# A change to a kernel

A Trainium2 kernel in raw Bass. Each change is traced through the code before it is run; then its result is given, and at the end why.

## The inputs

From the reference program:

~~~python
D_MODEL = 1024
BATCH = 1
SEQ = 512
DEPTH = 2
DEC_BATCH = 8
DEC_SEQ = 4
PAST_LEN = 4096
PAGE_SIZE = 128
HG_HEADS = 4
HG_DK = 128
HG_DV = 128
GLA_HEADS = 4
GLA_DK = 64
GLA_DV = 128
GLA_RANK = 16
GLA_GATE_NORM = 16.0
ML_HEADS = 4
ML_DK = 128
ML_DV = 128
N_BRANCH = 3
BRANCH_W = 512
D_FF = 2816
CHUNK = 64
EPS = 1e-6
NEG_BIG = -1e30
_SPLIT_SIZES = (
    HG_HEADS * HG_DK, HG_HEADS * HG_DK, HG_HEADS * HG_DV, HG_HEADS * HG_DV,
    GLA_HEADS * GLA_DK, GLA_HEADS * GLA_DK, GLA_HEADS * GLA_DV, GLA_HEADS * GLA_DV,
    GLA_RANK,
    ML_HEADS * ML_DK, ML_HEADS * ML_DK, ML_HEADS * ML_DV, ML_HEADS * ML_DV,
    ML_HEADS, ML_HEADS,
    N_BRANCH * D_MODEL,
)
D_IN = int(sum(_SPLIT_SIZES))
_SPLIT_IDX = [int(v) for v in np.cumsum(_SPLIT_SIZES)[:-1]]
kernel_name = "hybrid_hgrn2_gla_mlstm_macaron_step"
_drawn_inputs = setup_inputs
def setup_inputs(seed: int = 0) -> dict:
    key = jax.random.key(seed)
    ks = jax.random.split(key, 32)
    nrm = lambda k, shape, scale: jax.random.normal(k, shape, jnp.float32) * scale
    gain = lambda k, shape: 1.0 + nrm(k, shape, 0.02)
    hd = (DEPTH, DEC_BATCH)
    return {
        "x_prompt": nrm(ks[0], (BATCH, SEQ, D_MODEL), 1.0),
        "x_sample": nrm(ks[1], (DEC_BATCH, DEC_SEQ, D_MODEL), 1.0),
        "state_hgrn": nrm(ks[2], hd + (HG_HEADS, HG_DK, HG_DV), 0.5),
        "state_gla": nrm(ks[3], hd + (GLA_HEADS, GLA_DK, GLA_DV), 1.0),
        "state_mlstm_C": nrm(ks[4], hd + (ML_HEADS, ML_DK, ML_DV), 0.5),
        "state_mlstm_n": nrm(ks[5], hd + (ML_HEADS, ML_DK), 0.5),
        "state_mlstm_m": nrm(ks[6], hd + (ML_HEADS,), 1.0),
        "ffn1_norm": gain(ks[7], (DEPTH, D_MODEL)),
        "ffn1_w_up": nrm(ks[8], (DEPTH, D_MODEL, 2 * D_FF), D_MODEL ** -0.5),
        "ffn1_w_down": nrm(ks[9], (DEPTH, D_FF, D_MODEL), D_FF ** -0.5),
        "mix_norm": gain(ks[10], (DEPTH, D_MODEL)),
        "w_in": nrm(ks[11], (DEPTH, D_MODEL, D_IN), D_MODEL ** -0.5),
        "hgrn_lb_raw": nrm(ks[12], (DEPTH, HG_HEADS * HG_DK), 0.1),
        "hgrn_out_norm": gain(ks[13], (DEPTH, HG_DV)),
        "gla_w_gate_lr": nrm(ks[14], (DEPTH, GLA_RANK, GLA_HEADS * GLA_DK), GLA_RANK ** -0.5),
        "gla_b_gate": nrm(ks[15], (DEPTH, GLA_HEADS * GLA_DK), 0.1),
        "gla_out_norm": gain(ks[16], (DEPTH, GLA_DV)),
        "mlstm_b_i": nrm(ks[17], (DEPTH, ML_HEADS), 0.1),
        "mlstm_b_f": jnp.linspace(3.0, 6.0, ML_HEADS, dtype=jnp.float32)[None, :] + nrm(ks[18], (DEPTH, ML_HEADS), 0.1),
        "mlstm_out_norm": gain(ks[19], (DEPTH, ML_DV)),
        "w_branch": nrm(ks[20], (DEPTH, N_BRANCH, BRANCH_W, D_MODEL), BRANCH_W ** -0.5),
        "w_out": nrm(ks[21], (DEPTH, D_MODEL, D_MODEL), D_MODEL ** -0.5),
        "ffn2_norm": gain(ks[22], (DEPTH, D_MODEL)),
        "ffn2_w_up": nrm(ks[23], (DEPTH, D_MODEL, 2 * D_FF), D_MODEL ** -0.5),
        "ffn2_w_down": nrm(ks[24], (DEPTH, D_FF, D_MODEL), D_FF ** -0.5),
        "final_norm": gain(ks[25], (D_MODEL,)),
    }
def setup_inputs(seed=0):
    import zlib
    import numpy as np
    out = dict(_drawn_inputs(seed))
    spreads = {}
    factors = {'ffn1_norm': 2.777,
     'hgrn_out_norm': 17.89,
     'gla_out_norm': 20.216,
     'mlstm_out_norm': 23.489,
     'ffn2_norm': 5.245,
     'final_norm': 7.84}
    for name, (base, spread) in spreads.items():
        noise = np.random.default_rng([zlib.crc32(name.encode()), seed]).standard_normal(out[name].shape)
        drawn = base * np.exp(spread * noise) if base else spread * noise
        out[name] = jnp.asarray(drawn.astype(out[name].dtype))
    for name, factor in factors.items():
        out[name] = (out[name] * factor).astype(out[name].dtype)
    return out
~~~

## The kernel

This version passes the check below. Parts that the changes do not touch are left out, as marked.

~~~python
import itertools
import numpy as np
from contextlib import ExitStack
import concourse.bass as bass
from concourse import mybir
F32, F32R, U8 = mybir.dt.float32, mybir.dt.float32r, mybir.dt.uint8
ALU = mybir.AluOpType
ACT = mybir.ActivationFunctionType
P = 128
D_MODEL, D_FF, DEPTH = 1024, 2816, 2
SEQ, DEC_B, DEC_T = 512, 8, 4
SMP = DEC_B * DEC_T
TOK = SEQ + SMP
HALF = TOK // 2
KT = D_MODEL // P
HEADS, CH = 4, 128
# ... lines 17 to 20 left out
ROOT_EPS = 1e-3 * (P // 32) ** 0.5
# ... lines 22 to 62 left out
P_HN, P_BG, P_BI, P_BF, P_LR = 24, 27, 29, 30, 31
NPAR = P_LR + 256
C_ID, C_DIAG, C_NEG = 0, 128, 256
C_NEGS = C_NEG + 128
C_SEL = C_NEGS + 32
# ... lines 68 to 85 left out
    parts = []
# ... lines 87 to 158 left out
class Chain:
    def __init__(self, eng, sem):
        self.eng, self.sem, self.base, self.n = eng, sem, ONE, 0
    def did(self, ins):
        ins.then_inc(self.sem, 1)
        self.n += 1
    def sync(self):
        self.eng.wait_ge(self.sem, self.base + self.n)
    def link(self, ins):
        self.did(ins)
        self.sync()
def build(nc, wst, xT, par_d, lb_d, const_d, lvm_d, fg_d, st_h, st_g, st_c, st_n, st_m,
          yT, p_h, p_g, p_c, p_n, s_h, s_g, s_c, s_n, s_m, x_keep):
    ctx = ExitStack()
    with ctx:
        top = [(nc.sbuf_base + 31) // 32 * 32]
        def sb(name, shape, dt=F32, at=None):
            size = 1 if dt == U8 else 4
            for d in shape[1:]:
                size *= d
            if at is None:
                at = top[0]
                top[0] += (size + 31) // 32 * 32
            return nc.alloc_sbuf_tensor_at(name, shape, dt, offset=at), at
        X, X_at = sb("X", [P, KT, TOK])
        Hh, _ = sb("Hh", [P, KT, TOK], F32R)
        Hl, _ = sb("Hl", [P, KT, TOK], F32R)
        raw, _ = sb("raw", [P, RAW, 1024])
        Wh, _ = sb("Wh", [P, RING, 1024], F32R)
        Wl, _ = sb("Wl", [P, RING, 1024], F32R)
        const, const_at = sb("const", [P, C_SEL])
        selr, _ = sb("selr", [P, 2 * HEADS], F32R, const_at + (C_DIAG + 40) * 4)
        ones, _ = sb("ones", [P, P])
        par, _ = sb("par", [P, NPAR])
        parL, _ = sb("parL", [P, DEPTH, 31])
        lvm, _ = sb("lvm", [P, LEVELS * P], U8)
        lbs, _ = sb("lbs", [P, DEPTH, 4], at=const_at + (C_DIAG + 48) * 4)
        lbc, _ = sb("lbc", [P, 8], at=const_at + (C_DIAG + 56) * 4)
        lbt, _ = sb("lbt", [P, 24], at=const_at + (C_DIAG + 64) * 4)
        bmask, _ = sb("bmask", [P, DEC_B], at=const_at + (C_DIAG + 88) * 4)
# ... lines 199 to 205 stand in the diff
        osb, _ = sb("osb", [P, P], at=tmp_at + 4 * TOK * 4 + DEC_B * (SMP + DEC_T) * 4)
        dec, _ = sb("dec", [P, HEADS, NCH])
        decs, _ = sb("decs", [P, HEADS, DEC_B])
        wrow, _ = sb("wrow", [P, TOK])
# ... lines 210 to 216 stand in the diff
        nO, _ = sb("nO", [P, SMP + HEADS])
        nOt, _ = sb("nOt", [SMP + HEADS, P], at=nst_at)
        m0, _ = sb("m0", [HEADS, DEC_B])
        mO, _ = sb("mO", [HEADS, 1 + DEC_B])
        mch, _ = sb("mch", [HEADS, 1 + NCH])
        arena = top[0]
        setA, a_at = sb("setA", [P, 16, TOK])
        setB, b_at = sb("setB", [P, 16, TOK])
# ... lines 225 to 232 stand in the diff
        rows, _ = sb("rows", [P, 6, TOK], at=gates_at)
        row_hi, _ = sb("row_hi", [P, TOK], F32R, gates_at + 2 * TOK * 4)
        glr, _ = sb("glr", [16, TOK], at=gates_at + 6 * TOK * 4)
# ... lines 236 to 239 left out
        Mh, _ = sb("Mh", [P, KT, TOK], F32R, b_at)
        Ml, _ = sb("Ml", [P, KT, TOK], F32R, b_at + KT * TOK * 4)
        pair, _ = sb("pair", [P, 4, 512], at=vts_at)
        Sh, _ = sb("Sh", [P, 7, 512], F32R, kbuf_at)
        Sl, _ = sb("Sl", [P, 7, 512], F32R, kbuf_at + 7 * 512 * 4)
        wsum, _ = sb("wsum", [P, 3, 512], at=kbuf_at + 14 * 512 * 4)
        assert gates_at + KT * TOK * 4 == kbuf_at + 17 * 512 * 4
        hx_at = X_at + KT * TOK * 4
        gained, _ = sb("gained", [P, KT, TOK], at=hx_at)
# ... lines 249 to 251 left out
        tx, _ = sb("tx", [P, 2, FF_BLOCK, TOK], at=f1)
# ... lines 253 to 257 left out
        KB = [kbuf[:, :, :], R1[1][:, 2:4, :], R1[2]]
        KTOK = [R1[0], R1[1][:, 0:2, :], kbuf[:, :, :]]
        OB = [R1[0], kbuf[:, :, :], kbuf[:, :, :]]
        OH = [oh[0], oh[1], oh[0]]
        OL = [olo[0], olo[1], olo[0]]
        dps = [ctx.enter_context(nc.psum_tensor(f"dense{i}", [P, 2, 512], F32)) for i in range(2)]
        SA = ctx.enter_context(nc.psum_tensor("SA", [P, 2, 512], F32))
        SB = ctx.enter_context(nc.psum_tensor("SB", [P, 2, 512], F32))
        def sem(name):
            return ctx.enter_context(nc.semaphore(name))
# ... lines 268 to 311 left out
        den_sq, num_sq = sem("den_sq"), sem("num_sq")
        h_rs, h_of, h_hi, h_lo = sem("h_rs"), sem("h_of"), sem("h_hi"), sem("h_lo")
        br_sig = sem("br_sig")
# ... lines 315 to 325 stand in the diff
            return ap.rearrange("p (a b) -> p a b", a=2)
        def f32(ap):
            return ap.bitcast(F32)
        def kt(br, h):
            return h // 2 if br == 1 else h
# ... lines 331 to 546 left out
        def _(pe):
            def dense(p, t, ring, slot, use, hi, lo, k0, nk, first=None, part=None, opens=None, last=1, ks=None,
# ... lines 549 to 551 left out
                for k in ks or (range(nk) if part is None else range(part * nk // 2, (part + 1) * nk // 2)):
# ... lines 553 to 557 left out
                    for n, (w, x) in enumerate(((Wh, hi), (Wh, lo), (Wl, hi))):
                        for a in range(2):
                            mm = pe.matmul(dps[slot][:, a, 0:HALF], w[:, ring, w0:w0 + 128],
# ... lines 561 to 565 left out
                if part != 0 and (ks is None or ks[-1] == nk - 1):
                    mm.then_inc(tile_done, last)
            def rms(n):
                last = n == 3 * DEPTH
                pe.wait_ge(ssq_ready, n + 1)
                for a in range(2):
                    mm = pe.matmul(SB[:, a, 0:HALF], ones[:, :], tmp[:, 3, a * HALF:(a + 1) * HALF],
                                   start=True, stop=not last)
                if last:
                    pe.wait_ge(sq_in, n * KT + KT)
                    for a in range(2):
                        mm = pe.matmul(SB[:, a, 0:HALF], ones[:, :], tmp[:, 5, a * HALF:(a + 1) * HALF],
                                       start=False, stop=True)
                mm.then_inc(rms_sum, 1)
            def ffn(L, t0, p0, norm_no, which):
                hi, lo = ((Hh, Hl), (Mh, Ml))[which]
# ... lines 582 to 586 left out
                def fast(i):
# ... lines 588 to 591 left out
                    for q, out, opens, copied, read, x in (
# ... lines 593 to 610 left out
                        for k in range(4):
                            for m, (w, xs) in enumerate(((Sh, x[0]), (Sh, x[1]), (Sl, x[0]))):
                                mm = pe.matmul(out, w[:, q, k * 128:(k + 1) * 128], xs[:, k, :],
                                               start=(opens and k == 0 and m == 0), stop=(k == 3 and m == 2),
                                               skip_group_check=True)
                        mm.then_inc(prod_done, 1)
# ... lines 617 to 650 left out
            def sample_products(br):
                for hh in range(HEADS):
                    mm = pe.matmul(SB[0:SMP, 0, hh * SMP:(hh + 1) * SMP], KB[br][:, kt(br, hh), SEQ:TOK],
                                   R0[br][:, hh, SEQ:TOK], start=True, stop=True)
                return mm
            def state_query(L, br, h, out):
                n = st_no(br, h)
                pe.wait_ge(st_in[n % 4], st_count(L, n))
                pe.sem_inc(step_began, 1)
                for b in range(DEC_B):
                    j = b % 4
                    pe.matmul(out[j * SMP:(j + 1) * SMP, :], qm[:, b * SMP:(b + 1) * SMP], sst[n][:, b, :],
# ... lines 663 to 671 stand in the diff
                kind, br, h = s
                no = L * NSTEPS + STEP_NO[s]
                pe.wait_ge(dve_step, ONE + no)
                pe.wait_ge(act_step, ONE + no)
                pe.sem_inc(step_began, 1)
                mm = None
                Q, K, V = R0[br], KB[br], R2[br]
                Tk, att_ = KTOK[br], att
                if kind == "rows":
# ... lines 681 to 683 left out
                    for i in range(2):
                        for a in range(2):
                            bank = (SA, SB)[i]
                            mm = pe.matmul(bank[:, a, 0:HALF], par[0:16, P_LR + i * 128:P_LR + (i + 1) * 128],
                                           glr[:, a * HALF:(a + 1) * HALF], start=True, stop=True)
                elif kind == "cols":
                    pe.wait_ge(row_x, L + 1)
                    pe.wait_ge(row_e, L + 1)
                    pe.sem_inc(step_began, 1)
                    for r, c0 in ((4, 0), (5, 32)):
# ... lines 694 to 700 stand in the diff
                elif kind == "v":
# ... lines 702 to 708 stand in the diff
                        for c in range(NCH):
                            cs = slice(c * CH, (c + 1) * CH)
                            mm = pe.matmul(SA[:, i, cs], K[:, kt(br, hh), cs], Q[:, hh, cs], start=True, stop=True)
                    if h == 0:
                        mm = sample_products(br)
                elif kind == "lv":
                    bs, hf = 1 << h, 1 << (h - 1)
                    for hh in range(0, HEADS, 2 if br == 1 else 1):
                        for c in range(NCH):
                            col = (hh % 2) * 256 + c * 64
                            if br == 1:
                                qs = Q[:, hh:hh + 2, c * CH:(c + 1) * CH].rearrange("p h (n b) -> p h n b", b=bs)
                                o = SA[:, hh // 2, :].rearrange("p (h n) -> p h n", h=2)
                                for s0 in range(0, CH, bs) if hf >= 32 else (0,):
                                    e, n = (s0 + hf, 1) if hf >= 32 else (CH, CH // bs)
                                    o0 = c * 64 + s0 // bs * hf
                                    mm = pe.matmul(o[s0:e, :, o0:o0 + n * hf].rearrange("p h (n b) -> p h n b", b=hf),
# ... lines 726 to 728 left out
                            if hf >= 32:
                                for s0 in range(0, CH, bs):
                                    o0 = col + s0 // bs * hf
                                    mm = pe.matmul(SA[s0:s0 + hf, hh // 2, o0:o0 + hf],
# ... lines 733 to 737 left out
                            mm = pe.matmul(SA[:, hh // 2, col:col + 64], K[:, kt(br, hh), c * CH:(c + 1) * CH],
                                           q, start=True, stop=True)
                    if h <= S_LEVELS:
                        mm = sample_products(br)
                elif kind == "a":
# ... lines 743 to 752 left out
                    mm = pe.matmul(SA[:, 0, :], s0, wparts[g0, 0:SEQ], start=True, stop=True)
                elif kind == "k":
                    nt = 2 if br == 1 else 4
                    for i in range(nt):
                        if h == 0:
                            for c in range(NCH):
# ... lines 759 to 765 stand in the diff
                    for hh in range(HEADS):
                        for c in range(NCH):
                            cs = slice(c * CH, (c + 1) * CH)
                            if br == 1:
                                e = 64 * (hh % 2)
                                mm = pe.matmul(SA[e:e + 64, hh // 2, cs], Tk[:, hh // 2, c * CH + e:c * CH + e + 64],
                                               V[:, hh, cs], start=True, stop=True)
                            else:
                                mm = pe.matmul((SA, SB)[hh // 2][:, hh % 2, cs], Tk[:, hh, cs], V[:, hh, cs],
                                               start=True, stop=True)
                elif kind == "un":
                    for hh in range(HEADS):
# ... lines 778 to 785 stand in the diff
                    heads = [(hh, slice(hh * SMP, (hh + 1) * SMP)) for hh in range(HEADS)]
                    for hh, g in heads:
                        pe.matmul(SA[g, 0, :], ones[:, 0:SMP], att[:, hh, 0:SEQ], start=True, stop=False,
                                  skip_group_check=True)
                    for c in range(1, NCH):
                        for hh, g in heads:
                            cs = slice(c * CH, (c + 1) * CH)
# ... lines 793 to 802 left out
                    for hh, g in heads:
                        mm = pe.matmul(SB[g, 1, 0:SMP], sel(2, hh), wrow[64:68, SEQ:TOK], start=True,
                                       stop=True)
                elif kind == "o":
                    for c in range(NCH):
                        cs = slice(c * CH, (c + 1) * CH)
                        pe.matmul(SA[:, 0, cs], V[:, h, cs], att[:, h, cs], start=True, stop=(c == 0))
                        if c:
                            ps = slice((c - 1) * CH, c * CH)
                            pe.matmul(SA[:, 0, cs], K[:, kt(br, h), ps], Q[:, h, cs], start=False, stop=True)
# ... lines 813 to 825 stand in the diff
                    if h < HEADS - 1:
                        mm = state_query(L, br, h + 1, SA[:, 0, HALF:HALF + P])
                mm.then_inc(pe_step, 1)
            def sel(q, h):
                return stack[32 * q:32 * q + 4, h:h + 1].to_broadcast([4, SMP])
# ... lines 831 to 858 left out
        def _(act):
# ... lines 860 to 864 left out
            def act_norm(n):
# ... lines 866 to 869 left out
                ch.link(act.activation(halves(tmp[:, 2, :]), SB[:, :, 0:HALF], ACT.Ln, bias=epsc[:, 0:1],
                                       scale=1.0 / D_MODEL))
                act.activation(tmp[:, 2, :], tmp[:, 2, :], ACT.Exp, scale=-0.5).then_inc(rs_ready, 1)
            def mix_norm(L):
                def hi(k):
                    act.wait_ge(norm_h, L * KT + (k + 1))
                    act.activation(Hh[:, k, :], tmp[:, k % 2, :], ACT.Copy).then_inc(norm_hi, 1)
# ... lines 877 to 883 left out
            def high(f, i, q):
# ... lines 885 to 888 left out
                act.activation(Sh[:, q, :], slot(q), ACT.Copy).then_inc(q_hi, 1)
# ... lines 890 to 892 left out
            def ffn(L, t0, norm_no, which):
# ... lines 894 to 896 left out
                def products(i, a, b, ahead=True):
# ... lines 898 to 902 left out
                    act.activation(tmp[:, 3, 0:HALF], SA[:, 0, 0:HALF], ACT.Copy).then_inc(prod_copy, 1)
# ... lines 904 to 908 left out
                    act.activation(tmp[:, j, HALF:TOK], SB[:, 0, 0:HALF], ACT.Copy).then_inc(prod_copy, 1)
# ... lines 910 to 918 left out
                    act.activation(Ah[:, hidden_at(i, a, b), :], tmp[:, j:j + 1, :], ACT.Copy).then_inc(ffn_hi, 1)
                def scaled(k):
                    for a, m in enumerate((k, k + 4)):
                        act.activation(tx[:, k % 2, 4 + k // 2 * 2 + a, :], X[:, m, :], ACT.Copy,
                                       scale=weights[:, m:m + 1]).then_inc(t_ab, 1)
                def combined_hi(g):
                    act.wait_ge(t_sum, f * 8 + 4 * g + 4)
                    act.activation(Th[which][:, 2 * g:2 * g + 2, :, :].rearrange("p k a b -> p k (a b)"),
                                   tx[:, :, 4 + 2 * g:6 + 2 * g, :].rearrange("p k a b -> p k (a b)"),
                                   ACT.Copy).then_inc(t_hi, 1)
# ... lines 929 to 933 left out
                for b, nf in enumerate((FF_BLOCK, FF_BLOCK, FF_LAST)):
                    if b == 0:
                        for j in range(2):
# ... lines 937 to 942 left out
                            act.activation(Ah[:, j:j + 1, :], tmp[:, j:j + 1, :], ACT.Copy).then_inc(ffn_hi, 1)
# ... lines 944 to 995 left out
            def square_and_hi(dst, m, g0, slot, use, done, hi_first=False):
# ... lines 997 to 1001 left out
                act.activation(dst[:, m, :], X[:, m, :], ACT.Copy,
                               scale=par[:, g0 + m:g0 + m + 1]).then_inc(done, 1)
# ... lines 1004 to 1010 left out
            def gain(m):
                act.activation(gained[:, m, :], X[:, m, :], ACT.Copy, scale=fg[:, m:m + 1]).then_inc(norm_hi, 1)
            def tile_wait(L, t):
                act.wait_ge(tile_done, ONE + TILE_BASE[L] + (MIX_T0 + t + 1))
            def tile(L, t):
# ... lines 1016 to 1022 left out
                elif t in range(HF, HG):
# ... lines 1024 to 1028 left out
                    act.activation(halves(kbuf[:, t - HF, :]), ps, ACT.Sigmoid, scale=-1.0).then_inc(free, 1)
# ... lines 1030 to 1037 left out
                elif t in range(HI, HF) or t in range(GK, GG) or t in range(GV, G0) or ML_AT.get(t, 12) < 12:
                    tile_wait(L, t)
                    scale = 1.0
# ... lines 1041 to 1046 left out
                    else:
                        u = ML_AT[t]
                        dst = (R0, R1, R2)[u // 4][2][:, u % 4, :]
                        if u // 4 == 1:
                            scale = float(P) ** -0.5
                    act.activation(halves(dst), ps, ACT.Copy, scale=scale).then_inc(free, 1)
# ... lines 1053 to 1085 left out
            def step(L, s):
                kind, br, h = s
                no = L * NSTEPS + STEP_NO[s]
                Q, K, V, Tk, O = R0[br], KB[br], R2[br], KTOK[br], OB[br]
# ... lines 1090 to 1093 left out
                if kind == "rows":
# ... lines 1095 to 1098 left out
                    ch.did(act.activation(rows[0:4, 2, :], rows[0:4, 1, :], ACT.Abs,
                                          bias=par[0:4, P_BF:P_BF + 1]))
                    ch.sync()
                    ch.link(act.activation(setB[:, 6:8, :], setB[:, 4:6, :], ACT.Exp, scale=-1.0))
                    act.activation(setB[:, 6:8, :], setB[:, 6:8, :], ACT.Ln, bias=1.0).then_inc(la_2, 1)
                    act.wait_ge(la_3, L * 1 + 1)
                    ch.did(act.activation(setB[:, 4:6, :], setB[:, 4:6, :], ACT.Exp, scale=1.0 / 16))
# ... lines 1106 to 1114 stand in the diff
                    act.activation(att[0:SMP, h, SEQ:TOK], att[0:SMP, h, SEQ:TOK], ACT.Exp).then_inc(e_exp, 1)
                elif kind == "k":
                    nt = 2 if br == 1 else 4
                    if h == 0:
                        for i in range(nt):
                            src = (SA, SB)[i // 2]
                            if br == 2:
                                for c in range(NCH):
                                    cs = slice(c * CH, (c + 1) * CH)
                                    ch.did(act.activation(Tk[:, i, cs], src[:, i % 2, cs], ACT.Copy,
                                                          scale=colW[:, c * 4 + i:c * 4 + i + 1]))
# ... lines 1126 to 1138 stand in the diff
                    dma_state(L, h - 1, False)
                elif kind == "ns":
                    ch.link(act.activation(nOt[:, :], SA[0:SMP + HEADS, 0, 0:P], ACT.Copy))
                    act.dma_start(s_n[L, :, :], nOt[0:SMP, :]).then_inc(out_sem, 16)
                    act.dma_start(p_n[L, :, :], nOt[SMP:SMP + HEADS, :]).then_inc(out_sem, 16)
                elif kind == "den":
                    for dst, bank in ((tmp[:, 5, :], SA), (wrow, SB)):
                        act.activation(dst[:, 0:SEQ], bank[:, 0, :], ACT.Square, scale=ROOT_EPS).then_inc(den_sq, 1)
                        act.activation(dst[:, SEQ:TOK], bank[:, 1, 0:SMP], ACT.Square,
                                       scale=ROOT_EPS).then_inc(den_sq, 1)
                elif kind == "o":
# ... lines 1150 to 1169 left out
                    if h == 0:
                        act.wait_ge(dve_step, ONE + L * NSTEPS + (STEP_NO[("u", br, 0)] + 1))
                        for i in range(2 if br == 1 else 4):
                            dst = (p_h, p_g, p_c)[br]
                            act.dma_start(dst[L, i, :, :], K[:, i, 3 * CH:4 * CH]).then_inc(out_sem, 16)
                    return
                elif kind == "z":
                    idx = L * 12 + (br * 4 + h)
                    ch.link(act.activation(halves(tmp[:, 5, :]), SA[:, :, 0:HALF], ACT.Ln,
                                           bias=epsc[:, 1:2] if br == 2 else epsc[:, 0:1],
                                           scale=1.0 / P))
                    act.activation(tmp[:, 5, :], tmp[:, 5, :], ACT.Exp, scale=-0.5).then_inc(h_rs, 1)
# ... lines 1182 to 1189 left out
                    act.activation(OH[br][:, h, :], O[:, h, :], ACT.Copy).then_inc(h_hi, 1)
# ... lines 1191 to 1197 left out
            act.dma_start(const[:, C_ID:C_DIAG], const_d[:, C_ID:C_DIAG]).then_inc(consts_in, 16)
            act.dma_start(const[:, C_NEG:C_SEL], const_d[:, C_NEG:C_SEL]).then_inc(consts_in, 16)
            act.dma_start(bmask[:, :], const_d[:, C_BM:C_BM + DEC_B]).then_inc(consts_in, 16)
# ... lines 1201 to 1204 left out
            for m in range(KT):
                act.wait_ge(x_in[m // 2], 16)
                act.activation(Hh[:, m, :], X[:, m, :], ACT.Copy,
                               scale=parL[:, DEPTH - 1, m:m + 1]).then_inc(norm_hi, 1)
            for m in range(KT):
                act.activation(gates[:, m, :], X[:, m, :], ACT.Square).then_inc(sq_in, 1)
            for L in range(DEPTH):
# ... lines 1212 to 1217 left out
                for s in ORDER:
# ... lines 1219 to 1225 left out
                    elif s[0] == "out":
                        act.dma_start(s_m[L, :, :], mO[:, :]).then_inc(out_sem, 16)
                        act.wait_ge(x_store, L * 16 + 16)
                        for m in range(KT + 1):
                            if m < KT:
                                act.wait_ge(mg_f, (L * KT + m) + 1)
                                act.activation(Hh[:, m, :], X[:, m, :], ACT.Copy).then_inc(mg_hi, 1)
# ... lines 1233 to 1260 left out
        def _(dve):
# ... lines 1262 to 1267 left out
            TT, TS, STT = dve.tensor_tensor, dve.tensor_scalar, dve.scalar_tensor_tensor
# ... lines 1269 to 1279 left out
            def scaled_lo(dst, hi, m, g, n, his=norm_hi, los=norm_lo):
                dve.wait_ge(his, n * KT + (m + 1))
                STT(dst[:, m, :], X[:, m, :], g, f32(hi[:, m, :]), ALU.mult, ALU.subtract).then_inc(los, 1)
            def mix_norm(L):
# ... lines 1284 to 1289 left out
                def lo(k):
                    dve.wait_ge(norm_hi, n * KT + (k + 1))
                    TT(Hl[:, k, :], tmp[:, k % 2, :], f32(Hh[:, k, :]), ALU.subtract).then_inc(norm_lo, 1)
# ... lines 1293 to 1314 left out
            def low(f, i, q):
                dve.wait_ge(q_hi, (PAIR0[f] + i) * 7 + (q + 1))
                TT(Sl[:, q, :], slot(q), f32(Sh[:, q, :]), ALU.subtract).then_inc(q_lo, 1)
# ... lines 1318 to 1325 stand in the diff
                a, b = lbt[:, 0:4], lbt[:, 4:8]
                ch.link(TT(lbt[:, 16:20], a, b, ALU.max))
                ch.did(TT(lbt[:, 8:12], a, lbt[:, 16:20], ALU.subtract))
                ch.did(TT(lbt[:, 12:16], b, lbt[:, 16:20], ALU.subtract))
# ... lines 1330 to 1352 left out
            def ffn(L, t0, norm_no, which):
                rs = halves(tmp[:, 2, :])
                h0, h1 = slice(0, HALF), slice(HALF, TOK)
                def combined(g, steps=range(4)):
                    base = f * 8 + 4 * g
                    A, B = (tx[:, :, 4 + 2 * g + a, :] for a in range(2))
                    if steps[0] == 0:
                        dve.wait_ge(t_ab, f * 8 + 4 * g + 4)
                        TT(A[:, :, h0], A[:, :, h0], A[:, :, h1], ALU.subtract).then_inc(t_sum, 1)
                        dve.wait_ge(t_sum, base + 1)
                        TT(A[:, :, h1], A[:, :, h1], B[:, :, h1], ALU.subtract).then_inc(t_sum, 1)
                        dve.wait_ge(t_sum, base + 2)
                    if steps[-1] == 3:
                        TT(B[:, :, h1], B[:, :, h1], A[:, :, h0], ALU.add).then_inc(t_sum, 1)
                        dve.wait_ge(t_sum, base + 3)
                        TT(B[:, :, h0], B[:, :, h1], B[:, :, h0], ALU.subtract).then_inc(t_sum, 1)
                def combined_lo(g):
                    dve.wait_ge(t_hi, f * 2 + g + 1)
                    TT(Tl[which][:, 2 * g:2 * g + 2, :, :].rearrange("p k a b -> p k (a b)"),
                       tx[:, :, 4 + 2 * g:6 + 2 * g, :].rearrange("p k a b -> p k (a b)"),
                       f32(Th[which][:, 2 * g:2 * g + 2, :, :]).rearrange("p k a b -> p k (a b)"),
                       ALU.subtract).then_inc(t_lo, 1)
# ... lines 1375 to 1385 left out
                def hidden_lo(f, j, at):
                    dve.wait_ge(ffn_hi, f + 1)
                    TT(Al[:, at, :], tmp[:, j:j + 1, :], f32(Ah[:, at, :]), ALU.subtract).then_inc(ffn_lo, 1)
                def weights(n):
# ... lines 1390 to 1392 left out
                    TT(wsum[:, 0, :], pair[:, 2, :], pair[:, 3, :], ALU.add).then_inc(w_sum, 1)
                    dve.wait_ge(w_sum, n * 4 + 1)
                    TT(wsum[:, 1, :], wsum[:, 0, :], pair[:, 0, :], ALU.add).then_inc(w_sum, 1)
                    TT(pair[:, 2, :], pair[:, 0, :], pair[:, 2, :], ALU.add).then_inc(w_sum, 1)
                    dve.wait_ge(w_sum, n * 4 + 2)
                    TT(wsum[:, 2, :], pair[:, 1, :], wsum[:, 1, :], ALU.add).then_inc(w_sum, 1)
                    for q, src in ((A11, pair[:, 0, :]), (S2, wsum[:, 1, :]), (S1, wsum[:, 0, :]),
                                   (A12, pair[:, 1, :])):
                        dve.wait_ge(q_hi, n * 7 + (q + 1))
                        TT(Sl[:, q, :], src, f32(Sh[:, q, :]), ALU.subtract).then_inc(q_lo, 1)
# ... lines 1403 to 1406 left out
                def products(i, a, b, ahead=True):
# ... lines 1408 to 1410 left out
                    U, V, G, root = tmp[:, 3, :], tmp[:, j, :], tmp[:, 4 + j, :], tmp[:, 2, :]
                    product(n, 2)
                    dve.wait_ge(prod_copy, n * 2 + 1)
                    TT(U[:, h1], SA[:, 1, h0], U[:, h0], ALU.subtract).then_inc(prod_read, 1)
# ... lines 1415 to 1421 left out
                    TT(V[:, h0], SA[:, 1, h0], U[:, h0], ALU.subtract).then_inc(prod_read, 1)
                    dve.wait_ge(prod_copy, n * 2 + 2)
                    dve.wait_ge(prod_read, 5 + n * 5 + 3)
                    TT(V[:, h1], V[:, h0], V[:, h1], ALU.subtract).then_inc(pair_mid, 1)
# ... lines 1426 to 1428 left out
                    TT(U[:, h1], SB[:, 0, h0], U[:, h1], ALU.subtract).then_inc(prod_read, 1)
# ... lines 1430 to 1437 left out
                    TT(V[:, h0], V[:, h0], SB[:, 1, h0], ALU.subtract).then_inc(prod_read, 1)
                    dve.wait_ge(prod_read, 5 + n * 5 + 5)
                    dve.wait_ge(ffn_gate, t + 1)
                    TT(V, V, G, ALU.mult).then_inc(pair_mid, 1)
# ... lines 1442 to 1640 left out
            def step(L, s):
                kind, br, h = s
                no = L * NSTEPS + STEP_NO[s]
                Q, K, V, Tk, O = R0[br], KB[br], R2[br], KTOK[br], OB[br]
                nt = 2 if br == 1 else 4
                dve.wait_ge(pe_step, ONE + no + 1)
# ... lines 1647 to 1659 stand in the diff
                    a = att[:, 2 * h:2 * h + 2, 0:SEQ].rearrange("p h (c t) -> p h c t", t=CH)
                    ch.did(TT(a, SA[:, :, :].rearrange("p h (c t) -> p h c t", t=CH),
                              ident.unsqueeze(1).unsqueeze(1).to_broadcast([P, 2, NCH, CH]), ALU.mult))
                    if h == 0:
                        ch.did(TT(att[0:SMP, :, SEQ:TOK],
                                  SB[0:SMP, 0, 0:4 * SMP].rearrange("p (h t) -> p h t", t=SMP),
                                  ident[0:SMP, 0:SMP].unsqueeze(1).to_broadcast([SMP, 4, SMP]), ALU.mult))
# ... lines 1667 to 1699 left out
                elif kind == "a":
# ... lines 1701 to 1709 left out
                    ch.did(TT(Q[:, h, SEQ:TOK], Q[:, h, SEQ:TOK], SB[:, 0, 64:96], ALU.mult))
                    ch.did(dve.tensor_copy(dec[:, h, :], SB[:, 1, CH - 1:SEQ:CH]))
                    ch.did(dve.tensor_copy(decs[:, h, :], SB[:, 0, 64 + DEC_T - 1:96:DEC_T]))
                    dve.wait_ge(e_exp, (L * HEADS + h) * 2 + 2)
# ... lines 1714 to 1721 stand in the diff
                    for c in range(1, NCH):
                        ch.sync()
                        for i in range(nt):
                            cs, ps = slice(c * CH, (c + 1) * CH), slice((c - 1) * CH, c * CH)
                            ch.did(STT(K[:, i, cs], K[:, i, ps], dec[:, i, c:c + 1],
                                       (SA, SB)[i // 2][:, i % 2, cs], ALU.mult, ALU.add))
                elif kind == "un":
                    U = SA[:, 0, 0:16].rearrange("p (h c) -> p h c", c=4)
# ... lines 1730 to 1740 left out
                    ch.did(TT(qnS[:, :, :].rearrange("p h (b t) -> p h b t", t=DEC_T),
                              Q[:, :, SEQ:TOK].rearrange("p h (b t) -> p h b t", t=DEC_T),
                              nS[:, :].rearrange("p (b h) -> p h b", h=4).unsqueeze(3).to_broadcast(
                                  [P, HEADS, DEC_B, DEC_T]), ALU.mult))
                elif kind == "den":
                    dve.wait_ge(den_sq, L * 4 + 4)
# ... lines 1747 to 1754 stand in the diff
                        g = slice(h * SMP, (h + 1) * SMP)
                        dve.wait_ge(num_sq, (L * HEADS + h) * 2 + 2)
                        ch.did(STT(tmp[g, 2, :], wrow[g, :], HUGE, tmp[g, 2, :], ALU.min, ALU.add))
                elif kind == "z":
                    sl = slice(64 * (h % 2), 64 * (h % 2) + 64) if br == 1 else slice(0, P)
# ... lines 1760 to 1763 left out
                    TT(st[sl].rearrange("p (a b) v -> p a (b v)", a=2),
                       st[sl].rearrange("p (a b) v -> p a (b v)", a=2), SB[sl, :, :], ALU.add).then_inc(st_upd, 1)
# ... lines 1766 to 1773 left out
                    TT(OL[br][:, h, :], O[:, h, :], f32(OH[br][:, h, :]), ALU.subtract).then_inc(h_lo, 1)
# ... lines 1775 to 1805 left out
            def merged_lo(L, m):
                dve.wait_ge(mg_hi, (L * KT + m) + 1)
                TT(Hl[:, m, :], X[:, m, :], f32(Hh[:, m, :]), ALU.subtract).then_inc(mg_lo, 1)
# ... lines 1809 to 1822 left out
            for L in range(DEPTH):
# ... lines 1824 to 1836 left out
                for m in range(KT):
# ... lines 1838 to 1840 left out
                    TT(halves(X[:, m, :]), dps[g % 2][:, :, 0:HALF], halves(X[:, m, :]),
                       ALU.add).then_inc(slot_free[g % 2], 1)
# ... lines 1843 to 1861 left out
        def put(tiles, at=0):
# ... lines 1863 to 1876 left out
        at = np.cumsum([0] + sizes)
# ... lines 1878 to 1937 left out
    const, lvm = constants()
# ... lines 1939 to 1973 left out
~~~

## The check

Each version is built for the chip and then run in the instruction-level simulator with its race detector on. The run must end, and the outputs must be finite and agree with the reference within bounds. A version can fail by a data race, a semaphore race, a deadlock, NaN or inf, wrong values, a read of memory that it has not written, or a refusal by the build. The simulator fills memory that was never written with NaN and refuses most reads of bytes that still belong to an earlier tile. The race detector takes semaphore waits and drains, with what follows from them, as order. Queue order serves between TensorE's matmuls and transposes, except in the row-tile case below; on another engine it does not order a compute instruction's write after an earlier compute instruction's read, whatever the distance. It also counts as data races, when nothing orders them, two engines on one PSUM bank and 32-partition quadrant, reads included; two matmuls from different row tiles of one tiling mode into one bank and quadrant; and two Pool instructions in which different Q7 cores both read or both write the same 16 partitions, the cores being counted from each operand's start partition. A wait on an engine's compute instruction covers its earlier compute instructions. Most reads of SBUF or PSUM bytes last written under another tensor's name are refused, padding included.

## Change 1, to the kernel above

~~~diff
--- before.py
+++ after.py
@@ -199,7 +199,7 @@
         fg, _ = sb("fg", [P, KT])
         epsc, _ = sb("epsc", [P, 2])
         tmp, tmp_at = sb("tmp", [P, 6, TOK])
-        vblk, _ = sb("vblk", [2 * SMP, 512], at=tmp_at + 3 * TOK * 4)
+        vblk, _ = sb("vblk", [P, 512], F32R, tmp_at + 3 * TOK * 4)
         qm, _ = sb("qm", [P, DEC_B * (SMP + DEC_T)], at=tmp_at + 4 * TOK * 4)
         nPb, _ = sb("nPb", [P, HEADS, NCH - 1, SMP], at=tmp_at + 5 * TOK * 4)
         qnS, _ = sb("qnS", [P, HEADS, SMP], at=tmp_at + 5 * TOK * 4 + HEADS * (NCH - 1) * SMP * 4)
@@ -210,7 +210,7 @@
         wparts, _ = sb("wparts", [P, TOK], F32R)
         colG, _ = sb("colG", [P, 16])
         colW, _ = sb("colW", [P, 16])
-        colS, _ = sb("colS", [2 * SMP, 8])
+        colS, _ = sb("colS", [P, 8])
         nst, nst_at = sb("nst", [SMP + HEADS, P])
         nS, _ = sb("nS", [P, SMP])
         nP, _ = sb("nP", [P, HEADS, NCH])
@@ -225,8 +225,9 @@
         kbuf, kbuf_at = sb("kbuf", [P, 4, TOK])
         att, att_at = sb("att", [P, 4, TOK])
         gates, gates_at = sb("gates", [P, KT, TOK])
-        vts, vts_at = sb("vts", [2 * SMP, 4, P])
-        kts, _ = sb("kts", [2 * SMP, 4, P])
+        vts, vts_at = sb("vts", [SMP, 4, P])
+        kst, _ = sb("kst", [P, 2, 4, P], F32R)
+        vst, _ = sb("vst", [P, 4, P], F32R)
         st_at = ([X_at + 2 * n * TOK * 4 for n in range(4)] + [gates_at + n * TOK * 4 for n in (4, 6)]
                  + [b_at + n * TOK * 4 for n in (4, 6, 12, 14)])
         sst = [sb(f"sst{n}", [P, DEC_B, P], at=at)[0] for n, at in enumerate(st_at)]
@@ -315,11 +316,16 @@
         mg_f, mg_hi, mg_lo = sem("mg_f"), sem("mg_hi"), sem("mg_lo")
         x_back = [sem(f"x_back{m}") for m in range(KT)]
         sq_in = sem("sq_in")
+        v_hi, k_hi = sem("v_hi"), sem("k_hi")
         y_ready, y_out = sem("y_ready"), sem("y_out")
         out_sem = sem("out_sem")
         ident = const[:, C_ID:C_ID + 128]
         stack = const[:, C_DIAG:C_DIAG + SMP]
-        own = const[0:2 * SMP, C_DIAG + SMP:C_DIAG + SMP + 4]
+        own = const[:, C_DIAG + SMP:C_DIAG + SMP + 4]
+        own_key = const[:, C_DIAG + 96:C_DIAG + 100]
+        half_of = const[:, C_DIAG + 100:C_DIAG + 102]
+        pairs = const[0:SMP, C_DIAG + 104:C_DIAG + 108]
+        colK = const[:, C_DIAG + 108:C_DIAG + 116]
         def mask(l):
             return lvm[:, (l - 1) * P:l * P]
         def halves(ap):
@@ -663,9 +669,11 @@
                               start=(b < 4), stop=(b > 4), skip_group_check=True)
                 return pe.matmul(out[0:SMP, :], att[0:SMP, h, SEQ:TOK], vts[0:SMP, h, :], start=False, stop=True,
                                  skip_group_check=True)
-            def both(out, in_, idn):
+            def four(out, in_, idn):
                 tpose(out[0:SMP, :], in_, idn)
-                return pe.matmul(out[SMP:2 * SMP, :], in_, idn, start=True, stop=True)
+                for j in range(1, 4):
+                    mm = pe.matmul(out[j * SMP:(j + 1) * SMP, :], in_, idn, start=True, stop=True)
+                return mm
             def tpose(out, in_, idn):
                 return pe.transpose(out, in_, idn)
             def step(L, s):
@@ -694,7 +702,7 @@
                         for c in range(NCH):
                             tpose(SA[:, 0, c0 + c * 4:c0 + c * 4 + 4], rows[0:4, r, c * CH:(c + 1) * CH],
                                   ident[0:4, 0:4])
-                        both(SA[0:2 * SMP, 1, c0:c0 + 4], rows[0:4, r, SEQ:TOK], ident[0:4, 0:4])
+                        four(SA[:, 1, c0:c0 + 4], rows[0:4, r, SEQ:TOK], ident[0:4, 0:4])
                     pe.wait_ge(m_in, L * 32 + 32)
                     pe.sem_inc(step_began, 1)
                     mm = tpose(SB[:, 0, 0:SMP], nst[0:SMP, :], ident[0:SMP, 0:SMP])
@@ -702,7 +710,7 @@
                     for i in range(2):
                         for c in range(NCH):
                             tpose(SA[:, i, c * CH:(c + 1) * CH], V[:, 2 * h + i, c * CH:(c + 1) * CH], ident)
-                        mm = both(SB[0:2 * SMP, 0, i * P:(i + 1) * P], V[:, 2 * h + i, SEQ:TOK], ident)
+                        mm = four(SB[:, 0, i * P:(i + 1) * P], V[:, 2 * h + i, SEQ:TOK], ident)
                 elif kind == "d":
                     for i in range(2):
                         hh = 2 * h + i
@@ -759,7 +767,7 @@
                                 mm = tpose((SA, SB)[i // 2][:, i % 2, c * CH:(c + 1) * CH],
                                            K[:, i, c * CH:(c + 1) * CH], ident)
                         else:
-                            both(SA[0:2 * SMP, 0, i * P:(i + 1) * P], K[:, i, SEQ:TOK], ident)
+                            four(SA[:, 0, i * P:(i + 1) * P], K[:, i, SEQ:TOK], ident)
                     if h == 1:
                         mm = state_query(L, br, 0, SA[:, 1, 0:P])
                 elif kind == "u":
@@ -778,8 +786,9 @@
                         for c in range(NCH):
                             pe.matmul(SA[:, 0, hh * 4 + c:hh * 4 + c + 1], Tk[:, hh, c * CH:(c + 1) * CH],
                                       ones[:, 0:1], start=True, stop=True)
-                        mm = pe.matmul(SA[:, 0, 64 + hh * 8:72 + hh * 8], kts[0:SMP, hh, :],
-                                       bmask[0:SMP, :], start=True, stop=True)
+                        for i in range(2):
+                            c0 = 64 + hh * 8 + i * 4
+                            mm = pe.matmul(SA[:, 0, c0:c0 + 4], f32(kst[:, i, hh, :]), own_key, start=True, stop=True)
                 elif kind == "ns":
                     mm = tpose(SA[0:SMP + HEADS, 0, 0:P], nO[:, :], ident)
                 elif kind == "den":
@@ -813,13 +822,7 @@
                     mm = pe.matmul(SA[:, 1, 0:SMP], osb[:, :], stack, start=True, stop=True)
                 elif kind == "z":
                     for i in range(2):
-                        if br == 1:
-                            e = 64 * (h % 2)
-                            pe.matmul(SB[e:e + 64, i, :], kts[i * SMP:(i + 1) * SMP, h // 2, e:e + 64],
-                                      vblk[i * SMP:(i + 1) * SMP, :], start=True, stop=True)
-                        else:
-                            pe.matmul(SB[:, i, :], kts[i * SMP:(i + 1) * SMP, h, :],
-                                      vblk[i * SMP:(i + 1) * SMP, :], start=True, stop=True)
+                        pe.matmul(SB[:, i, :], kst[:, i, kt(br, h), :], vblk[:, :], start=True, stop=True)
                     for a in range(2):
                         mm = pe.matmul(SA[:, a, 0:HALF], ones[:, :], tmp[:, 2, a * HALF:(a + 1) * HALF],
                                        start=True, stop=True)
@@ -1106,9 +1109,11 @@
                     ch.link(act.activation(rows[0:4, 2, :], rows[0:4, 2, :], ACT.Exp, scale=-1.0))
                     act.activation(rows[0:4, 2, :], rows[0:4, 2, :], ACT.Ln, bias=1.0).then_inc(row_y, 1)
                 elif kind == "v":
+                    act.activation(vst[:, 2 * h:2 * h + 2, :].rearrange("p a b -> p (a b)"),
+                                   SB[:, 0, 0:2 * P], ACT.Copy).then_inc(v_hi, 1)
+                    act.activation(vts[:, 2 * h:2 * h + 2, :].rearrange("p a b -> p (a b)"),
+                                   SB[0:SMP, 0, 0:2 * P], ACT.Copy).then_inc(v_hi, 1)
                     ch.did(act.activation(V[:, 2 * h:2 * h + 2, 0:SEQ], SA[:, :, :], ACT.Copy))
-                    ch.did(act.activation(vts[:, 2 * h:2 * h + 2, :].rearrange("p a b -> p (a b)"),
-                                          SB[0:2 * SMP, 0, 0:2 * P], ACT.Copy))
                 elif kind == "a":
                     act.wait_ge(d_exp, (L * HEADS + h) + 1)
                     act.activation(att[:, h, 0:SEQ], att[:, h, 0:SEQ], ACT.Exp).then_inc(e_exp, 1)
@@ -1126,13 +1131,14 @@
                             elif i % 2 == 0:
                                 ch.did(act.activation(Tk[:, i:i + 2, 0:SEQ], src[:, :, :], ACT.Copy))
                     else:
+                        for e in range(2):
+                            for i in range(nt if br == 2 else 0):
+                                act.activation(kst[:, e, i, :], SA[:, 0, i * P:(i + 1) * P], ACT.Copy,
+                                               scale=colK[:, 4 * e + i:4 * e + i + 1]).then_inc(k_hi, 1)
+                            if br < 2:
+                                act.activation(kst[:, e, 0:nt, :].rearrange("p a b -> p (a b)"),
+                                               SA[:, 0, 0:nt * P], ACT.Copy, scale=half_of[:, e:e + 1]).then_inc(k_hi, 1)
                         ch.did(act.activation(osb[:, :], SA[:, 1, 0:P], ACT.Copy))
-                        for i in range(nt if br == 2 else 0):
-                            ch.did(act.activation(kts[:, i, :], SA[0:2 * SMP, 0, i * P:(i + 1) * P], ACT.Copy,
-                                                  scale=colS[:, 4 + i:5 + i]))
-                        if br < 2:
-                            ch.did(act.activation(kts[:, 0:nt, :].rearrange("p a b -> p (a b)"),
-                                                  SA[0:2 * SMP, 0, 0:nt * P], ACT.Copy))
                 elif kind == "lv" and br == 1 and h in (5, 6):
                     g = MIX_T0 + TILE_AT["b", 0, KT - 1]
                     act.wait_ge(slot_free[g % 2], ONE + TILE_BASE[L] // 2 + (g // 2 + 1))
@@ -1318,8 +1324,17 @@
             def bounds():
                 for j in range(4):
                     ch.did(dve.tensor_copy(stack[j * SMP:(j + 1) * SMP, :], ident[0:SMP, 0:SMP]))
-                for j in range(2):
-                    ch.did(dve.tensor_copy(own[j * SMP:(j + 1) * SMP, :], bmask[0:SMP, 4 * j:4 * j + 4]))
+                ch.did(dve.memset(own_key, 0.0))
+                ch.did(TT(own[0:SMP, :], bmask[0:SMP, 0:4], bmask[0:SMP, 4:8], ALU.add))
+                ch.link(TT(pairs, bmask[0:SMP, 0:DEC_B:2], bmask[0:SMP, 1:DEC_B:2], ALU.add))
+                ch.link(TT(half_of[0:SMP, :], pairs[:, 0:4:2], pairs[:, 1:4:2], ALU.add))
+                for j in range(4):
+                    g = slice(j * SMP, (j + 1) * SMP)
+                    if j:
+                        ch.did(dve.tensor_copy(own[g, :], own[0:SMP, :]))
+                        ch.did(dve.tensor_copy(half_of[g, :], half_of[0:SMP, :]))
+                    if j % 2 == 0:
+                        ch.did(dve.tensor_copy(own_key[g, :], own[0:SMP, :]))
                 ch.sync()
                 ch.did(dve.tensor_copy(selr[:, 0:HEADS], stack[:, 0:HEADS]))
                 ch.did(dve.tensor_copy(selr[64:P, HEADS:2 * HEADS], stack[64:P, 0:HEADS]))
@@ -1647,13 +1662,19 @@
                 ch.sync()
                 if kind == "rows":
                     rows_step(L)
-                elif kind == "v" and (br, h) == (0, 0):
-                    ch.did(dve.memset(qm[:, :], 0.0))
+                elif kind == "v":
+                    if (br, h) == (0, 0):
+                        ch.did(dve.memset(qm[:, :], 0.0))
+                    dve.wait_ge(v_hi, L * 12 + (br * 2 + h) * 2 + 2)
+                    for g in (slice(SMP, 2 * SMP), slice(3 * SMP, P)):
+                        x = vst[g, 2 * h:2 * h + 2, :].rearrange("p a b -> p (a b)")
+                        ch.did(TT(x, SB[g, 0, 0:2 * P], f32(x), ALU.subtract))
                 elif kind == "cols":
                     ch.did(dve.tensor_copy(colG[:, :], SA[:, 0, 0:16]))
                     ch.did(dve.tensor_copy(colW[:, :], SA[:, 0, 32:48]))
-                    ch.did(dve.tensor_copy(colS[:, 0:4], SA[0:2 * SMP, 1, 0:4]))
-                    ch.did(dve.tensor_copy(colS[:, 4:8], SA[0:2 * SMP, 1, 32:36]))
+                    ch.did(dve.tensor_copy(colS[:, 0:4], SA[:, 1, 0:4]))
+                    for e in range(2):
+                        ch.did(TS(colK[:, 4 * e:4 * e + 4], SA[:, 1, 32:36], half_of[:, e:e + 1], None, ALU.mult))
                     ch.did(dve.tensor_copy(nS[:, :], SB[:, 0, 0:SMP]))
                     ch.did(TT(wparts[96:100, :], rows[0:4, 1, :], f32(row_hi[0:4, :]), ALU.subtract))
                 elif kind == "d":
@@ -1714,8 +1735,18 @@
                     ch.did(TT(att[:, h, 0:SEQ], att[:, h, 0:SEQ], SA[:, 1, :], ALU.mult))
                     ch.did(TT(att[0:SMP, h, SEQ:TOK], att[0:SMP, h, SEQ:TOK], SB[0:SMP, 0, 32:64], ALU.mult))
                 elif kind == "k":
+                    lo = slice(2 * SMP, P)
                     if h == 0:
                         own_queries(br, 0)
+                    else:
+                        dve.wait_ge(k_hi, L * 12 + (2, 4, 12)[br])
+                    for e in range(2 * h):
+                        for i in range(nt if br == 2 else 0):
+                            ch.did(STT(kst[lo, e, i, :], SA[lo, 0, i * P:(i + 1) * P], colK[lo, 4 * e + i:4 * e + i + 1],
+                                       f32(kst[lo, e, i, :]), ALU.mult, ALU.subtract))
+                        if br < 2:
+                            x = kst[lo, e, 0:nt, :].rearrange("p a b -> p (a b)")
+                            ch.did(STT(x, SA[lo, 0, 0:nt * P], half_of[lo, e:e + 1], f32(x), ALU.mult, ALU.subtract))
                 elif kind == "u":
                     for i in range(nt):
                         ch.did(dve.tensor_copy(K[:, i, 0:CH], (SA, SB)[i // 2][:, i % 2, 0:CH]))
@@ -1747,8 +1778,8 @@
                     ch.did(TT(wrow[:, :], wrow[:, :], tmp[:, 5, :], ALU.max))
                 elif kind == "o":
                     ch.did(TT(vblk[:, :].rearrange("p (b v) -> p b v", v=P),
-                              vts[:, h, :].unsqueeze(1).to_broadcast([2 * SMP, 4, P]),
-                              own.unsqueeze(2).to_broadcast([2 * SMP, 4, P]), ALU.mult))
+                              f32(vst[:, h, :]).unsqueeze(1).to_broadcast([P, 4, P]),
+                              own.unsqueeze(2).to_broadcast([P, 4, P]), ALU.mult))
                     if h < HEADS - 1:
                         own_queries(br, h + 1)
                     if br == 2:
~~~

### Trace

1. The diff, in order.
 - `vblk` goes from [64,512] F32 to [P,512] F32R, at the same offset in row 3 of `tmp`.
 - `colS` gets 128 partitions and the same bytes per partition.
 - `vts` shrinks to 32 partitions and `kts` goes. `kst` [P,2,4,P] and `vst` [P,4,P], both F32R, arrive.
 - Semaphores `v_hi` and `k_hi` are new.
 - `own` covers 128 partitions. `own_key`, `half_of`, `pairs` and `colK` are views of `const`, columns C_DIAG+96 to +116.
 - `both` becomes `four`: one transpose and three matmuls, to partitions 0, 32, 64 and 96. It is used in "cols", "v" and "k".
 - "un" uses `kst` with `own_key`. "z" becomes one 128-row F32R matmul per half.
 - ACT "v" and "k" write the high parts. `bounds` builds the masks. DVE "v" and "k" write the low parts, "cols" writes `colK`, and "o" builds `vblk`.

2. Layout. `vts` is 4·128·4 = 2048 B, `kst` 2·4·128·4 = 4096 B and `vst` 2048 B, 8192 B together. `pair` at `vts_at` is 4·512·4 = 8192 B, so the new buffers fit exactly under `pair`, which the earlier version already had to place. Does a `pair` load now hit `kst` or `vst` while they are live? Rows 0 and 1 of `pair` already lay on `vts` and `kts`, live until the last "o" and "z". Rows 2 and 3 are newly shared. The lines that issue the loads are left out, so this stays open.

3. Constant columns. The views inside the C_DIAG block are `stack` 0..31, `own` 32..35, `selr` 40..47, `lbs` 48..55, `lbc` 56..63, `lbt` 64..87 and `bmask` 88..95. The new ones are 96..99, 100..101, 104..107 and 108..115, below 128. The two `const` DMAs fill only `C_ID:C_DIAG` and `C_NEG:C_SEL`. All four new views belong to `const` and are written through it, so no name changes.

4. `bounds` by hand. `own[0:32]` is column b plus column b+4 of `bmask`. `pairs` holds batches {0,1}, {2,3}, {4,5}, {6,7}, and the `half_of` columns are p0+p1 and p2+p3, batches 0–3 and 4–7. Is a value read too early on DVE? `ch.link` on `pairs` waits for the memset and for `own` too, and the second link waits for `half_of`. Only then do j=0..3 copy. `own_key` is zeroed whole, then groups 0 and 2 are filled, after the memset's wait. Two-input adds start at partition 0 on both inputs. Closed.

5. `four`. In "v", `in_` is [128,32] and the identity [128,128], giving [32,128] at 0, 32, 64 and 96 of SB bank 0. Does this collide on PE? All use the same rows; only the column tile changes. The Trainium skill's PSUM page allows different column tiles in one bank and forbids different row tiles. In "cols" the contraction is rows 0..3 for every copy, again one row tile. Each `start=True` clears bits only in its own quadrant and no sum is open there. Closed.

6. "v" hand-off. ACT writes all of `vst[:,2h:2h+2]` from SB, then `vts` from SB[0:32], each adding 1 to `v_hi`. With L=0, br=0, h=0 DVE waits for 2; br=1, h=0 gives 6; L=1, br=2, h=1 gives 12+10+2 = 24, which equals 2 layers × 6 steps × 2. This takes the steps in br, h order; `ORDER` is left out, though nothing printed contradicts it. Both ACT reads of SB bank 0 are over when DVE reads it, and ACT's remaining read is of SA, other banks. Do the unchained `vst` and `vts` writes escape the ACT step's end? The V copy is last and uses `ch.did`, and a wait on it covers the earlier ones. Closed.

7. Low parts of v. Slices 32..63 and 96..127 become `SB - f32(x)`, so groups 0 and 2 hold v_hi and groups 1 and 3 v_lo. One input is PSUM and one SBUF at the same partitions: legal. The in-place form reads and writes the same addresses.

8. "k" hand-off. Per layer, br 0 adds 2, br 1 adds 2 and br 2 adds 2·4 = 8, so the running totals are 2, 4, 12, exactly `(2, 4, 12)[br]`; layer 1 adds 12. `range(2 * h)` is empty for h=0 and 0,1 for h=1. Could ACT and DVE meet in a bank? DVE starts after the last ACT read of SA bank 0. ACT's `osb` copy reads `SA[:, 1, ...]`, bank 1. `osb` moved last and is chained, so it covers the `kst` writes. ACT waits on nothing of DVE's in this step, so no cycle appears.

9. Low parts of k. `lo` is partitions 64..127. STT gives `(SA * scalar) - hi`, the scalar being `half_of` or `colK`, the same factor ACT used. Groups 0 and 1 are k_hi, 2 and 3 k_lo. `colK[:, 4e+i]` is row 5's column times `half_of[:, e]`, written in "cols". The scalar and SBUF input both start at 64.

10. The products. Groups 0..3 sum k_hi·v_hi + k_hi·v_lo + k_lo·v_hi + k_lo·v_lo, the full product. In half i `kst` is zero for tokens of the other half, and `vblk` keeps token columns by `own`, so block j in half 0 is batch j and in half 1 batch 4+j. The earlier `own` gave the same order, columns 4j to 4j+3. Output [128,512] fp32 is one bank. For br 1 the other head's 64 partitions are also written, but DVE reads only `SB[sl, :, :]`. Values agree.

11. "un". `own_key` is zero on groups 1 and 3, so each output is (k_hi + k_lo) summed per batch. Columns 64+hh·8+i·4 give hh·8+b, the old order. For br 2 all four tiles of `kst` are written. Both operands are fp32 and span 128 partitions.

12. Buffer reuse. `vblk` for h+1 is written in "o" after DVE's `pe_step` wait, which follows the "z" matmuls for h. `kst` of the next branch is written after PE has passed the earlier "z", as PE finishes matmuls in order. `vst` is read by DVE "o" and rewritten by ACT through the `dve_step`, PE, `pe_step` path; ACT's own generic wait is left out. The upper 64 partitions of `tmp` row 3 are newly taken, but any full-partition use there would already have hit the old `vblk`.

13. F32R operands. `kst`, `vst` and `vblk` are all written as F32R by ACT or DVE instructions, and "z" takes F32R on both sides. `vblk` is `vst` times 0 or 1, so nothing is lost. `colS[:, 4:8]` is no longer written; its printed reader in "k" is gone, and any other reader would be in left-out lines.

14. Weighing. No printed line gives a fault. The riskiest new access is DVE's read of SB and SA beside ACT, closed by `dve.wait_ge(v_hi, ...)` and `dve.wait_ge(k_hi, ...)` with matching counts. What remains open is the `pair` load against the wider `kst` and `vst`, and the semaphore total. The forecast is a pass.

Verdict before the run: it passes the check (chance of passing: 79 in 100).

### Result

The version passed the check.

## Why change 1 passed

A near version was refused by the build:

~~~text
AssertionError: matmul: the stationary operand (lhsT) lowers to [[8704, 128], [16, 2], [0, 4], [1, 16]], which must be a [K, M] pattern with exactly one free dimension (got 4 dims including the partition dim); slice or rearrange lhsT so its free dims merge (the compiler back end: "RHS AP can only have one free dimension")
  line 551, in build: @block.tensor
  line 865, in _: step(L, s)
  line 716, in step: mm = stacked(SB[:, 1, i * P:(i + 1) * P], V[:, 2 * h + i, SEQ:TOK], ident)
  line 673, in stacked: return pe.matmul(out, four, idn, start=True, stop=True)
~~~

From that version to this one (the hunks that bear on the fault; 9 others are left out):

~~~diff
--- before.py
+++ after.py
@@ -669,7 +670,9 @@
                 return pe.matmul(out[0:SMP, :], att[0:SMP, h, SEQ:TOK], vts[0:SMP, h, :], start=False, stop=True,
                                  skip_group_check=True)
-            def stacked(out, in_, idn):
-                four = in_.rearrange("p (a t) -> p a t", a=2).unsqueeze(2).to_broadcast([in_.shape[0], 2, 4, SMP // 2])
-                return pe.matmul(out, four, idn, start=True, stop=True)
+            def four(out, in_, idn):
+                tpose(out[0:SMP, :], in_, idn)
+                for j in range(1, 4):
+                    mm = pe.matmul(out[j * SMP:(j + 1) * SMP, :], in_, idn, start=True, stop=True)
+                return mm
             def tpose(out, in_, idn):
                 return pe.transpose(out, in_, idn)
@@ -700,10 +703,5 @@
                             tpose(SA[:, 0, c0 + c * 4:c0 + c * 4 + 4], rows[0:4, r, c * CH:(c + 1) * CH],
                                   ident[0:4, 0:4])
-                    tpose(SA[0:SMP, 1, 0:4], rows[0:4, 4, SEQ:TOK], ident[0:4, 0:4])
-                    stacked(SA[:, 1, 32:36], rows[0:4, 5, SEQ:TOK], ident[0:4, 0:4])
-                    stacked(SB[:, 1, 0:DEC_B], ident[0:SMP, 0:SMP], bmask[0:SMP, :])
-                    pe.matmul(SB[:, 1, DEC_B:DEC_B + 4],
-                              ident[0:4, 0:4].unsqueeze(1).unsqueeze(3).to_broadcast([4, 2, 4, SMP // 2]),
-                              ident[0:4, 0:4], start=True, stop=True)
+                        four(SA[:, 1, c0:c0 + 4], rows[0:4, r, SEQ:TOK], ident[0:4, 0:4])
                     pe.wait_ge(m_in, L * 32 + 32)
                     pe.sem_inc(step_began, 1)
@@ -713,6 +711,5 @@
                         for c in range(NCH):
                             tpose(SA[:, i, c * CH:(c + 1) * CH], V[:, 2 * h + i, c * CH:(c + 1) * CH], ident)
-                        tpose(SB[0:SMP, 0, i * P:(i + 1) * P], V[:, 2 * h + i, SEQ:TOK], ident)
-                        mm = stacked(SB[:, 1, i * P:(i + 1) * P], V[:, 2 * h + i, SEQ:TOK], ident)
+                        mm = four(SB[:, 0, i * P:(i + 1) * P], V[:, 2 * h + i, SEQ:TOK], ident)
                 elif kind == "d":
                     for i in range(2):
@@ -771,5 +768,5 @@
                                            K[:, i, c * CH:(c + 1) * CH], ident)
                         else:
-                            stacked(SA[:, 0, i * P:(i + 1) * P], K[:, i, SEQ:TOK], ident)
+                            four(SA[:, 0, i * P:(i + 1) * P], K[:, i, SEQ:TOK], ident)
                     if h == 1:
                         mm = state_query(L, br, 0, SA[:, 1, 0:P])
~~~

The riskiest place is the stationary operand from which the copies of the sample keys or values across the 128 partitions are made. The message states the deciding rule: lhsT "must be a [K, M] pattern with exactly one free dimension".

The near version broke it in `stacked`. `in_.rearrange("p (a t) -> p a t", a=2).unsqueeze(2).to_broadcast([in_.shape[0], 2, 4, SMP // 2])` lowers to `[16, 2], [0, 4], [1, 16]`. That is three free dims, and the zero step keeps them from merging. The reported call passes `V[:, 2 * h + i, SEQ:TOK]`.

The passing `four` hands over `in_` itself, 32 adjacent columns, and gets the copies from separate instructions: `tpose(out[0:SMP, :], in_, idn)`, then `pe.matmul(out[j * SMP:(j + 1) * SMP, :], in_, idn, start=True, stop=True)` for j = 1 to 3. In "z", `kst[:, i, kt(br, h), :]` is also one run of 128.

The four writes share a PSUM bank but use different column tiles and the same array rows, which the PSUM page allows. The DVE low parts start only after `dve.wait_ge(v_hi, L * 12 + (br * 2 + h) * 2 + 2)` and `dve.wait_ge(k_hi, L * 12 + (2, 4, 12)[br])`. These counts match ACT's increments.

On a chip. No chip run of this version is shown, and a pass in the simulator leaves that open.

The trace in hindsight. The forecast was right. Steps 6, 8 and 10 decided it: the counts 2, 6, 24 and 2, 4, 12 recount correctly, and the four groups do sum to the full product. Step 5 gave the shapes and tested the shared bank, but never tested lhsT for one free dimension, the rule on which the near version fell. Steps 6 and 12 rested partly on the left-out `ORDER` and ACT's left-out wait; step 2 left the `pair` loads open. The pass settles, for the simulator, the doubts about `pair` and the semaphore total.

To carry over. When a change replicates a matmul's stationary operand, write out the lowered access pattern of lhsT and check that its free dims merge into one; a zero-step dim between two others does not merge.
